# A change to a kernel

A Trainium2 kernel in raw Bass. Each change is traced through the code before it is run; then its result is given, and at the end why.

## The inputs

From the reference program:

~~~python
D_MODEL = 1024
BATCH = 1
SEQ = 256
DEPTH = 2
N_EVEN = (DEPTH + 1) // 2
N_ODD = DEPTH // 2
EPS = 1e-6
LRU_WIDTH = D_MODEL // 2
LRU_BLOCKS = 8
LRU_BLOCK = LRU_WIDTH // LRU_BLOCKS
CONV_W = 4
LRU_C = 8.0
FOX_HEADS = 8
FOX_HEAD_DIM = (D_MODEL // 2) // FOX_HEADS
FOX_WIDTH = FOX_HEADS * FOX_HEAD_DIM
Q_BLOCK = 128
EVEN_SPLITS = [LRU_WIDTH, 2 * LRU_WIDTH, 2 * LRU_WIDTH + FOX_WIDTH, 2 * LRU_WIDTH + 2 * FOX_WIDTH, 2 * LRU_WIDTH + 3 * FOX_WIDTH]
EVEN_IN = 2 * LRU_WIDTH + 3 * FOX_WIDTH + FOX_HEADS
GLA_HEADS = 4
GLA_DK = (D_MODEL // 2) // GLA_HEADS
GLA_DV = D_MODEL // GLA_HEADS
GLA_RANK = 16
GLA_TAU = 16.0
GLA_CHUNK = 64
GLA_KW = GLA_HEADS * GLA_DK
GLA_VW = GLA_HEADS * GLA_DV
ODD_SPLITS = [GLA_KW, 2 * GLA_KW, 2 * GLA_KW + GLA_VW, 2 * GLA_KW + 2 * GLA_VW]
ODD_IN = 2 * GLA_KW + 2 * GLA_VW + GLA_RANK
D_FF = 2816
N_EXPERTS = 8
TOP_K = 2
D_FF_EXPERT = 3584
N_MIXERS = 4
GROUP_W = D_MODEL // N_MIXERS
HEAD_DIM = 64
FFN_RESID = 0.5
SC_WIDTH = 3
def setup_inputs(seed=0):
    out = dict(first_inputs(seed))
    for name, value in second_inputs(seed + 1).items():
        if name != "x":
            out[name + "_2"] = value
    return out
def setup_inputs(seed=0):
    import zlib
    import numpy as np
    out = dict(_drawn_inputs(seed))
    spreads = {}
    factors = {'ev_ga_b': 8.0,
     'ev_gx_b': 8.0,
     'ev_f_b': 84.68,
     'od_gate_b': 8.159,
     'rk_k_a_2': 32.498,
     'od_head_norm': 2.757}
    for name, (base, spread) in spreads.items():
        noise = np.random.default_rng([zlib.crc32(name.encode()), seed]).standard_normal(out[name].shape)
        drawn = base * np.exp(spread * noise) if base else spread * noise
        out[name] = __import__('jax').numpy.asarray(drawn.astype(out[name].dtype))
    for name, factor in factors.items():
        out[name] = (out[name] * factor).astype(out[name].dtype)
    return out
~~~

## The kernel

This version passes the check below. Parts that the changes do not touch are left out, as marked.

~~~python
import math
from contextlib import ExitStack
import concourse.bass as bass
from concourse import mybir
F32 = mybir.dt.float32
F32R = mybir.dt.float32r
ALU = mybir.AluOpType
ACT = mybir.ActivationFunctionType
AX = mybir.AxisListType
P = 128
S = 256
TT = S // P
D = 1024
KT = D // P
F_DENSE = 2816 // P
NE = 8
GW = 512
GROUPS = 3584 // GW
RING = 6
LEAD = 3
EPS = 1e-6
# ... lines 22 to 25 left out
ARENA_W = 19696
# ... lines 27 to 46 left out
def build(nc, A, out):
    ctx = ExitStack()
    with ctx:
# ... lines 50 to 80 left out
        MOE = phase("moe", groups=NE * GROUPS, w1=A["od_exp_w1"][0], w3=A["od_exp_w3"][0], w2=A["od_exp_w2"][0])
# ... lines 82 to 102 left out
        XHI, XLO = X2[:, :, 0, :], X2[:, :, 1, :]
        H = sb("h", [P, TT, D])
# ... lines 105 to 118 left out
        IOTA = sb("iota", [P, P])
        ROWS = sb("rows", [P, 3, P])
        COLS = sb("cols", [P, 3, P])
        GBC = sb("gbc", [P, 2, D])
        STAT = sb("stat", [P, 84])
        ARENA_AT = -(-nc.sbuf_base // 32) * 32
        ARENA = sb("arena", [P, ARENA_W])
        HN = ARENA[:, ARENA_W - 2 * D:].rearrange("p (t d) -> p t d", t=TT)
# ... lines 127 to 144 left out
        BANKS = ctx.enter_context(nc.psum_tensor("bank", [P, 8, 512], F32))
        BANK = [BANKS[:, i, :] for i in range(8)]
        YB = [[BANK[4 + 2 * t + h] for h in range(2)] for t in range(TT)]
        YT = [BANKS[:, 4 + 2 * t:6 + 2 * t, :].rearrange("p a b -> p (a b)") for t in range(TT)]
        TURNED, TURNED_LOW, TURNED_MID = (4, 5, 6, 7), (4, 5, 0, 1), (4, 5, 2, 3)
        DIAG = HID[:, :, 0:P]
# ... lines 151 to 159 stand in the diff
        nab_ready gexp_ready bcum_ready bexp_ready kdec_ready kstp_ready
# ... lines 161 to 171 left out
        gbc_full = [sem(f"gbc_full{i}") for i in range(2)]
# ... lines 173 to 213 left out
        def col(name, i=0):
            if name == "norm_mix0":
                return FIRST_COLS[:, i:i + 1]
            tile, r = row_at[name]
            return COLS[:, tile, r + i:r + i + 1]
# ... lines 219 to 261 left out
        GATES = c(TT, NE)
        LOGITS, TOP, EQ1, EQ2 = c(TT, NE), c(TT, NE), c(TT, NE), c(TT, NE)
        GSM = c(TT, 8)
        SDEC = c(4, 4)
        ON = ARENA[:, MOE_OVER:MOE_OVER + 2 * D].rearrange("p (t d) -> p t d", t=TT)
        MSK, POS = c(TT, NE), c(TT, NE)
        FLAG = c(8)
        FLAG_I = FLAG[0:1, 0:1].bitcast(mybir.dt.int32)
# ... lines 270 to 276 left out
        XG = [[rounded(f"xg{b}{part}", KT, 2 * P) for part in ("hi", "lo")] for b in range(2)]
        PSEL = rounded("psel", TT, NE, P)
        PSELT = rounded("pselt", NE, S)
        YEH, YEL = rounded("yeh", D), rounded("yel", D)
        HNH, HNL = ([part[:, 4 * t:4 * t + 4, :] for t in range(TT)] for part in (XHI, XLO))
# ... lines 282 to 323 left out
        G, YSQ = c(2, S), c(2, S)
# ... lines 325 to 332 left out
        def quarters(ap):
            return ap.rearrange("p (a b) -> p a b", a=4)
        block = ctx.enter_context(nc.Block())
        def order(eng, name):
            n = [0]
            def step(ins):
                n[0] += 1
                ins.then_inc(s[name], 1)
                return n[0]
            def link(ins):
                eng.wait_ge(s[name], step(ins))
            link.step = step
            return link
# ... lines 346 to 349 left out
        def _(sp):
# ... lines 351 to 363 left out
            for ph in plan:
# ... lines 365 to 386 left out
                else:
# ... lines 388 to 397 left out
                    with sp.Fori(1, F // 2) as i:
# ... lines 399 to 402 left out
                        load(b + 5, (c0 + 10) % RING, rows(w2, (2 * i) * P))
                    load(c0 + 3 * F - 1, (c0 + 3 * F - 1) % RING, rows(w2, (F - 1) * P))
# ... lines 405 to 411 stand in the diff
        N_LOADS = len(row_loads) + 16 + 1
        @block.gpsimd
        def _(pool):
            link = order(pool, "pool_order")
            def select(t, op, fill_, pattern, base, cm):
                link(nc.gpsimd.affine_select(out=t, in_=t, compare_op=op, fill=fill_, base=base, pattern=pattern,
                                             channel_multiplier=cm))
# ... lines 419 to 461 left out
            for lv in range(6):
                half = 1 << lv
# ... lines 464 to 466 left out
                for c in range(2):
                    part = view[64 * c:64 * c + 64, :, 1, :]
# ... lines 469 to 472 left out
            for i, g in enumerate(gbc_list):
                if i >= 2:
                    pool.wait_ge(s["gbc_used"], i - 1)
                pool.dma_start(GBC[:, i % 2, :], g.rearrange("(a n) -> a n", a=1).broadcast_to([P, D]))\
                    .then_inc(gbc_full[i % 2], 16)
                if i == 0:
                    pool.wait_ge(s["mixer_done"], 1)
# ... lines 480 to 487 stand in the diff
                                     (SGW[:, :, :], A["sg_w_2"][l].rearrange("h t s -> t h s")),
                                     (SGB[:, :], A["sg_b_2"][l]),
                                     (SGG[:, :], A["sg_ln_w_2"][l:l + 1, :].broadcast_to([P, 256])),
                                     (SGBB[:, :], A["sg_ln_b_2"][l:l + 1, :].broadcast_to([P, 256]))):
                        pool.dma_start(dst, src).then_inc(s["up_in_ready"], 16)
# ... lines 493 to 502 left out
            def nxt(name, by=1):
                n[name] = n.get(name, 0) + by
                return n[name]
            return nxt
        def last_chunk(ph):
            return ph["c0"] + {"out": KT, "ffn": 3 * ph.get("tiles", 0), "moe": 12 * N_GROUPS}[ph["kind"]] - 1
# ... lines 509 to 511 left out
        def _(pe):
# ... lines 513 to 593 left out
            def keep_busy(bank, n):
                for _ in range(n):
                    mm(BANK[bank][:, 0:P], IDENT[:, :], IDENT[:, :], start=True, stop=True)
# ... lines 597 to 616 left out
                down(c_ + 3 * T - 1, cs + 3 * T - 1, t_ + T - 1, (ts + T - 1) % 2, banks, stop=True)
# ... lines 618 to 623 stand in the diff
                        pe.wait_ge(s["m_hidlo"], 2 * prior)
# ... lines 625 to 635 left out
                def down(c_, slot, start=False, stop=False):
                    for j in range(4):
                        pe.wait_ge(s["lo_ready"], c_ + j + 1)
                        wh, wl = WHI[:, (slot + j) % RING, :], WLO[:, (slot + j) % RING, :]
                        for t in range(TT):
                            for a, (x, w) in enumerate(((DHIDHI, wh), (DHIDHI, wl), (DHIDLO, wh))):
                                for h in range(2):
                                    last = mm(YB[t][h][:, :], x[:, t, j * P:(j + 1) * P], w[:, h * 512:(h + 1) * 512],
                                              start=(start and j == 0 and a == 0), stop=(stop and j == 3 and a == 2),
                                              skip_group_check=True)
                        last.then_inc(s["chunk_used"], 1)
                def turn_hidden(n):
                    pe.wait_ge(s["m_hid"], 2 * n + 2)
                    for t in range(TT):
# ... lines 650 to 660 stand in the diff
                        pe.wait_ge(s["m_hidlo"], 2 * G)
                        down(m_chunk(G, 8), m_chunk(G, 8), start=(G == 1))
                    turn_hidden(G)
                with pe.Fori(1, NE) as e:
                    for g in range(GROUPS):
# ... lines 666 to 669 left out
                        turn_hidden(GROUPS * e + g)
                pe.wait_ge(s["m_hidlo"], 2 * N_GROUPS)
# ... lines 672 to 686 stand in the diff
                    mm(bank[:, :], chosen, YEH[:, hs], start=True, stop=False)
                    return mm(bank[:, :], chosen, YEL[:, hs], start=False, stop=True)
                def aux(G, half):
                    e, g = divmod(G, GROUPS)
# ... lines 691 to 696 stand in the diff
                                          PSEL[:, t, 2 * u + el, :].bitcast(F32), IDENT[:, :])
                    elif g in (1, 2):
                        pe.wait_ge(s["aux_free"], naux[0])
                        pe.wait_ge(s["yel_ready"], 2 * e)
# ... lines 701 to 707 stand in the diff
                    naux[0] += 1
                def up_half(G, half):
# ... lines 710 to 712 left out
                    wait(pe, ("m_silu", "m_hid")[half], G - 1)
                    if G and G % (2 * GROUPS) == 0 and half == 0:
                        pe.wait_ge(s["aux_free"], naux[0])
                    bank = BANK[2 * (G % 2) + half]
# ... lines 717 to 724 stand in the diff
                            kt = 2 * j + kk
# ... lines 726 to 752 left out
                def last_down(first):
                    pe.wait_ge(s["m_hidlo"], N_GROUPS)
                    for h in range(2):
                        for j in range(4):
# ... lines 757 to 763 left out
                            if h:
# ... lines 765 to 776 stand in the diff
# ... lines 777 to 793 left out
            def turn_norm():
                keep_busy(3, 10)
                pe.wait_ge(s["h_ready"], nxt("h_ready", 2) - 1)
                keep_busy(3, 5)
                pe.wait_ge(s["ssq_ready"], nxt("ssq_ready", 2) - 1)
                keep_busy(3, 4)
                turn_tiles()
# ... lines 801 to 805 left out
            def turn_sums(banks):
                nxt("ssq_ready", 2)
                h = nxt("h_ready", 2)
                pe.wait_ge(s["h_ready"], h - 1)
                for b in range(4):
                    turn_block(banks, 0, b)
                pe.wait_ge(s["half_ready"], nxt("half_ready"))
                for b in range(4):
                    if b == 2:
                        pe.wait_ge(s["h_ready"], h)
                    turn_block(banks, 1, b).then_inc(s["tp_ready"], 1)
# ... lines 817 to 1052 left out
            def router():
                for kt in range(KT):
                    pe.wait_ge(s["x_ready"], nxt("x_ready"))
                    for a, (w, x) in enumerate(((0, XHI), (1, XHI), (0, XLO))):
                        last = mm(BANK[2][0:NE, 0:S], RTP[w][:, kt, :], x[:, kt, :],
                                  start=(kt == 0 and a == 0), stop=(kt == KT - 1 and a == 2))
                last.then_inc(s["score_ready"], 1)
                pe.wait_ge(s["logit_ready"], 17)
# ... lines 1061 to 1067 stand in the diff
                mm(BANK[0][:, 0:8], UPPER[:, :], MSK[:, 0, :], start=True, stop=True)
                mm(BANK[0][:, 8:16], ONES[:, :], MSK[:, 0, :], start=True, stop=False)
                mm(BANK[0][:, 8:16], UPPER[:, :], MSK[:, 1, :], start=False, stop=True).then_inc(s["pos_mm"], 1)
            def hybrid(l, pr, ou):
# ... lines 1072 to 1301 left out
                for pos, kt in enumerate(MIX_ORDER):
# ... lines 1303 to 1323 left out
                    for t in R(TT):
                        for a, (x, w) in enumerate(((XHI, wh), (XHI, wl), (XLO, wh))):
                            for h in R(2):
                                last = mm(YB[t][h][:, :], x[:, kt, t * P:(t + 1) * P], w[:, h * 512:(h + 1) * 512],
                                          start=(pos == 0 and a == 0), stop=(pos == KT - 1 and a == 2),
                                          skip_group_check=True)
# ... lines 1330 to 1342 left out
            turn_sums(TURNED_MID)
# ... lines 1344 to 1354 stand in the diff
                moe_sparse()
# ... lines 1356 to 1367 left out
        def _(act):
            nxt = counter()
            af = nc.scalar.activation
            top = [0]
# ... lines 1372 to 1376 left out
            def ahead(c_, lead=LEAD, end=N_CHUNKS):
                while top[0] < min(c_ + lead + 1, end):
                    split_hi(top[0], top[0] % RING, words(top[0]))
                    top[0] += 1
            def load_root():
                af(SCRATCH_COL, EPS_COL, ACT.Sqrt)
            def norm():
                for t in range(TT):
                    act.wait_ge(s["h_ready"], nxt("h_ready"))
                    mean_square(t)
            def unrooted_entry(name, banks):
                act.wait_ge(s["h_ready"], nxt("h_ready"))
                mean_square(0, HN[:, 0, :])
                act.wait_ge(s["h_ready"], nxt("h_ready"))
                gain(name, banks)
                mean_square(1, HN[:, 0, :])
# ... lines 1393 to 1404 left out
            def gain(name, banks=TURNED):
                for b in range(4):
                    act.wait_ge(s["tp_ready"], nxt("tp_ready"))
                    for j in range(2):
                        kt = 2 * b + j
                        af(XHI[:, kt, :], BANK[banks[b]][:, j * S:(j + 1) * S], ACT.Copy, scale=col(name, kt))\
                            .then_inc(s["xhi_ready"], 1)
# ... lines 1412 to 1459 left out
            def moe_dense():
# ... lines 1461 to 1466 left out
                def turned(n):
                    for t in range(TT):
                        act.wait_ge(s["d_tp"], 2 * n + t + 1)
                        nc.scalar.copy(DHIDHI[:, t, :], BANK[t][:, :]).then_inc(s["m_hidhi"], 1)
                act.wait_ge(s["hnl_ready"], TT)
                for b in range(4):
                    act.wait_ge(s["m_tp"], b + 1)
                    for j in range(2):
# ... lines 1475 to 1481 stand in the diff
                        if i == 7:
# ... lines 1483 to 1499 left out
            def moe_sparse():
                naux = [0]
                def aux(G, half):
                    e, g = divmod(G, GROUPS)
                    u = 2 * (g - 1) + half
                    if g in (1, 2):
                        naux[0] += 1
                        if e == 0:
                            act.wait_ge(s["aux_mm"], naux[0])
                            nc.scalar.copy(PSELT[:, 2 * u:2 * u + 2, :],
# ... lines 1510 to 1520 stand in the diff
                def group(G, i):
                    if i == 1:
                        aux(G, 0)
                    if i == 3:
                        act.wait_ge(s["chunk_used"], m_chunk(G, 3) + 1)
                        wait(act, "m_hid", G)
# ... lines 1527 to 1531 left out
                def expert_out(e, used):
# ... lines 1533 to 1543 stand in the diff
                        ahead(m_chunk(G, i), LEAD, end)
                        group(G, i)
                    if G and G % GROUPS == 0:
                        expert_out(G // GROUPS - 1, m_chunk(G, 11) + 1)
# ... lines 1548 to 1554 stand in the diff
            def post(ph):
                for t in range(TT):
                    if t < TT - 1:
                        act.wait_ge(s["y_ready"], ph["y"])
# ... lines 1559 to 1624 left out
                def copy(v):
                    t = v % 2
                    act.wait_ge(s["probt_ready"], v + 1)
                    wait(act, "pv_ready", v - 1)
                    bank = BANK[4 + t] if v < 8 else BANK[1]
                    nc.scalar.copy(PT[:, t, 0:t + 1, :], bank[:, 0:(t + 1) * P].rearrange("p (b q) -> p b q", b=t + 1))\
                        .then_inc(s["probt_copied"], 1)
# ... lines 1632 to 1676 left out
            def odd_mixer(pr, ou):
# ... lines 1678 to 1724 left out
                def squares(t):
                    for h in range(4):
                        b = ((4, 5), (0, 1))[t][h // 2]
                        af(HN[:, t, h * 256:(h + 1) * 256], BANK[b][:, (h % 2) * 256:(h % 2 + 1) * 256], ACT.Square,
                           scale=256 ** -0.5, accum_out=STAT[:, 8 + 4 * t + h:9 + 4 * t + h]).then_inc(s["o_ssq"], 1)
# ... lines 1730 to 1749 left out
            def gain_part(name, b):
                act.wait_ge(s["tp_ready"], nxt("tp_ready"))
                for j in range(2):
# ... lines 1753 to 1765 stand in the diff
                def last_of(u):
# ... lines 1767 to 1881 left out
            act.wait_ge(s["first_ready"], 1)
# ... lines 1883 to 1885 left out
# ... lines 1886 to 1896 stand in the diff
# ... lines 1897 to 1919 left out
        def _(dve):
# ... lines 1921 to 1924 left out
            def mark(name):
                marks[0] += 1
                V_.memset(STAT[:, 63 + marks[0]:64 + marks[0]], 0.0).then_inc(s[name], 1)
# ... lines 1928 to 1931 left out
            def ahead(c_, lead=LEAD, end=N_CHUNKS):
                while top[0] < min(c_ + lead + 1, end):
                    dve.wait_ge(s["hi_ready"], top[0] + 1)
                    split_lo(top[0] % RING, words(top[0]))
                    top[0] += 1
# ... lines 1937 to 1956 left out
            def inverse_root(root, at, half, whole, between=None):
                x, y, h, c_ = (STAT[:, at + 2 * i:at + 2 * i + 1] for i in range(4))
                link(V_.reciprocal(y, root))
                link(V_.tensor_scalar(h, y, x, y, ALU.mult, ALU.mult))
                made = link.step(V_.tensor_scalar(c_, h, -half, whole, ALU.mult, ALU.add))
                if between:
                    between()
                dve.wait_ge(s["dve_order"], made)
                return y, c_
            def ffn_roots(again=False):
                for t in range(TT):
# ... lines 1968 to 1971 left out
                    if again:
                        link(V_.scalar_tensor_tensor(ROOT_D[t], y, c_, ROOT[t], ALU.mult, ALU.mult))
                        V_.tensor_copy(ROOT[t], ROOT_D[t]).then_inc(s["diag_ready"], 1)
                        V_.tensor_scalar(ROOT_D[t], ROOT_D[t], D ** -0.5, None, ALU.mult)
# ... lines 1976 to 1990 stand in the diff
                    for j in range(2):
                        kt = 2 * b + j
                        V_.scalar_tensor_tensor(XLO[:, kt, :], BANK[banks[b]][:, j * S:(j + 1) * S], col(name, kt),
                                                XHI[:, kt, :].bitcast(F32), ALU.mult, ALU.subtract)\
                            .then_inc(s["x_ready"], 1)
            def ffn(ph, m=0, T=None, n=S, begun=False):
# ... lines 1997 to 2009 left out
                    V_.tensor_tensor(GATE[:, qb, :], GATE[:, qb, :], RX, ALU.mult).then_inc(s["gate_ready"], 1)
# ... lines 2011 to 2027 left out
                V_.tensor_copy(RX, BANK[4][:, 0:S]).then_inc(s["rx_made"], 1)
# ... lines 2029 to 2045 left out
                for j in (T - 2, T - 1):
# ... lines 2047 to 2049 left out
                    split(3 * j + 4, m)
# ... lines 2051 to 2056 stand in the diff
                        dve.wait_ge(s["m_silu"], 2 * n + t + 1)
                        V_.scalar_tensor_tensor(DHID[:, t, :], DSIL[:, t, :], gate(t), BANK[2 + t][:, :], ALU.mult,
                                                ALU.mult).then_inc(s["m_hid"], 1)
                def turned(n):
                    for t in range(TT):
                        dve.wait_ge(s["m_hidhi"], 2 * n + t + 1)
# ... lines 2063 to 2073 stand in the diff
                        if i == 7:
                            hidden(G, lambda t: GATES[:, t, 0:1])
# ... lines 2076 to 2089 left out
                    ahead(m_chunk(N_GROUPS, i))
# ... lines 2091 to 2100 stand in the diff
                                                   ALU.mult, ALU.add)
                def aux(G, half):
                    e, g = divmod(G, GROUPS)
                    u = 2 * (g - 1) + half
                    if g in (1, 2):
                        naux[0] += 1
                        if e:
                            dve.wait_ge(s["aux_mm"], naux[0])
# ... lines 2109 to 2129 stand in the diff
                        dve.wait_ge(s["chunk_used"], m_chunk(G, 7) + 1)
                        V_.tensor_tensor(HIDG, SILG, BANK[2 * (G % 2) + 1][:, :], ALU.mult).then_inc(s["m_hid"], 1)
                def expert_out(e):
                    for h in range(2):
                        dve.wait_ge(s["yeh_ready"], 2 * e + h + 1)
# ... lines 2135 to 2141 stand in the diff
                        ahead(m_chunk(G, i), LEAD, end)
# ... lines 2143 to 2191 left out
                        V_.tensor_tensor(HN[:, t, hs], YB[t][h][:, :], GBC[:, gi, hs], ALU.mult)                            .then_inc(s["y_gained"], 1)
# ... lines 2193 to 2233 left out
                V_.tensor_copy(COLS[:, 0, :], BANK[6][:, 0:P]).then_inc(s["cols_ready"], 1)
# ... lines 2235 to 2239 left out
                V_.scalar_tensor_tensor(SPN[:, :], SPX[:, :], -1.0, SPX[:, :], ALU.mult, ALU.min).then_inc(s["spx_ready"], 1)
# ... lines 2241 to 2304 left out
                V_.tensor_tensor(colr("norm_final", KT), colr("norm_final", KT), colr("ffn1_pre0", KT), ALU.mult)
# ... lines 2306 to 2378 left out
                V_.tensor_copy(RX, BANK[4][:, 0:S]).then_inc(s["rx_made"], 1)
                dve.wait_ge(s["rx_made"], nxt("rx_made"))
                dve.wait_ge(s["bank_free"], q0 + 1)
                V_.tensor_tensor(LRT[:, :], LRT[:, :], RX[0:16, :], ALU.mult).then_inc(s["lrt_ready"], 1)
# ... lines 2383 to 2478 left out
            def router():
                def spread(x):
                    return x.rearrange("p (a b) -> p a b", b=1).broadcast_to([P, TT, NE])
                def choose(chosen, m):
                    link(V_.tensor_reduce(GSM[:, :, m], LOGITS, AX.X, ALU.max))
                    link(V_.tensor_tensor(TOP, LOGITS, spread(GSM[:, :, m]), ALU.is_equal))
                    link(V_.scalar_tensor_tensor(TOP, IOTA[:, 0:NE].rearrange("p (a b) -> p a b", a=1)
                                                 .broadcast_to([P, TT, NE]), -float(NE), TOP, ALU.add, ALU.mult))
                    link(V_.tensor_reduce(GSM[:, :, 6], TOP, AX.X, ALU.min))
# ... lines 2488 to 2536 stand in the diff
                R = range
# ... lines 2538 to 2802 left out
            V_.tensor_copy(FIRST_COLS, BANK[0][:, 0:KT]).then_inc(s["first_ready"], 1)
# ... lines 2804 to 2814 left out
# ... lines 2815 to 2826 stand in the diff
            gi = gains_wait()
            for t in range(TT):
                dve.wait_ge(s["ssq_ready"], nxt("ssq_ready"))
                link(V_.tensor_scalar(STAT[:, 36 + t:37 + t], STAT[:, t:t + 1], EPS, None, ALU.add))
                dve.wait_ge(s["root_of_ssq"], nxt("root_of_ssq"))
# ... lines 2832 to 2880 left out
~~~

## The check

Each version is built for the chip and then run in the instruction-level simulator with its race detector on. The run must end, and the outputs must be finite and agree with the reference within bounds. A version can fail by a data race, a semaphore race, a deadlock, NaN or inf, wrong values, a read of memory that it has not written, or a refusal by the build. The simulator fills memory that was never written with NaN and refuses most reads of bytes that still belong to an earlier tile.

## Change 1, to the kernel above

~~~diff
--- before.py
+++ after.py
@@ -151,9 +151,9 @@
         EPS_COL, SCRATCH_COL = STAT[:, 60:61], STAT[:, 61:62]
         ROOT, ROOT_D = ([STAT[:, at + t:at + t + 1] for t in range(TT)] for at in (2, 76))
         names = """hi_ready lo_ready chunk_used bank_free silu_ready hidhi_made
-        hid_ready half_ready gate_lo gate_sum gate_ready up_lo rx_mm rx_made lrt_ready hid_made h_ready y_ready ssq_ready root_of_ssq y_ssq y_gained y_mean root_of_y diag_ready tp_ready xhi_ready x_ready ident_ready first_tp first_ready consts_ready cols_tp cols_ready
+        hid_ready half_ready gate_lo gate_sum gate_ready up_lo rx_mm rx_made row_root gate_order lrt_ready hid_made h_ready y_ready ssq_ready root_of_ssq y_ssq y_gained y_mean root_of_y diag_ready tp_ready xhi_ready x_ready ident_ready first_tp first_ready consts_ready cols_tp cols_ready
         loads_done gbc_used dve_order pool_order router_ready msk_ready pos_mm flag_ready
-        hng_ready hnh_ready hnl_ready psel_ready rows_done xgh_ready xgl_ready m_silu m_hid m_tp m_hidhi m_hidlo
+        hnh_ready hnl_ready psel_ready rows_done xgh_ready xgl_ready m_silu m_hid m_tp m_hidhi m_hidlo
         aux_mm aux_free yeh_ready yel_ready last_comb d_tp
         conv_ready gates_mm sig_ready aexp_ready lru_ready evhi_ready pn_ready root_in root_ready spx_ready spe_ready small_ready cum_ready cumev_ready
         score_ready logit_ready prob_ready probt_ready probt_copied pv_ready
@@ -405,7 +405,7 @@
             sp.wait_ge(s["h_ready"], 2 * 11)
             sp.dma_start(out[0].rearrange("(t p) d -> p t d", p=P), H[:, :, :]).then_inc(s["out_done"], 16)
             sp.wait_ge(s["out_done"], 16)
-        gbc_list = [A["norm_ffn"][1], A["norm_final"]]
+        gbc_list = [A["norm_final"]]
         for l in range(2):
             gbc_list += [A["ffn1_post_g_2"][l], A["mix_post_g_2"][l], A["ffn2_post_g_2"][l]]
         FIRST_LOADS = sum(tile == 0 for tile, _ in row_at.values()) + 16 + 1
@@ -480,8 +480,8 @@
                     pool.dma_start(GW2[:, :], A["od_gate_w2"][0]).then_inc(s["router_ready"], 16)
                     pool.dma_start(RT[:, :, :], A["od_router"][0].rearrange("(k p) e -> p k e", p=P))\
                         .then_inc(s["router_ready"], 16)
-                if i in (2, 5):
-                    l = (i - 2) // 3
+                if i in (1, 4):
+                    l = (i - 1) // 3
                     pool.wait_ge(s["mixer_done"], 2 + l)
                     for dst, src in ((UPW[0:32, :], A["rk_w_up_2"][l]), (UPW[32:64, :], A["rk_a_up_2"][l]),
                                      (UPW[64:128, :], A["rk_g_up_2"][l]),
@@ -618,6 +618,24 @@
             def halves(c_):
                 return (WHI[:, c_ % RING, :].rearrange("p (k n) -> p k n", k=2),
                         WLO[:, c_ % RING, :].rearrange("p (k n) -> p k n", k=2))
+            def gather(bank, p, u, q, a, start):
+                kt, src = 2 * u + q, (HNH, HNL)[a]
+                for t in range(TT):
+                    last = mm(bank[:, q * S:(q + 1) * S], src[t][:, kt // 2, kt % 2 * P:(kt % 2 + 1) * P],
+                              PSEL[:, t, 2 * p:2 * p + 2, :].rearrange("p a b -> p (a b)"),
+                              start=(start and t == 0), stop=(a == 1 and t == TT - 1), skip_group_check=True)
+                return last
+            def first_gather():
+                pe.wait_ge(s["hnh_ready"], TT)
+                pe.wait_ge(s["psel_ready"], 1)
+                for a in range(2):
+                    if a:
+                        pe.wait_ge(s["hnl_ready"], TT)
+                    for u in range(4):
+                        for q in range(2):
+                            last = gather(BANK[4 + u], 0, u, q, a, a == 0 and q == 0)
+                        if a:
+                            last.then_inc(s["rows_done"], 1)
             def moe_dense():
                 def up(c_, slot, prior):
                     if not (isinstance(prior, int) and prior == 0):
@@ -650,11 +668,12 @@
                         for j in range(4):
                             last = tr(BANK[t][:, j * P:(j + 1) * P], DHID[:, t, j * P:(j + 1) * P], IDENT[:, :])
                         last.then_inc(s["d_tp"], 1)
+                pe.wait_ge(s["xgl_ready"], KT)
                 for t in range(TT):
                     for last in turn_t(t):
                         if t == TT - 1:
                             last.then_inc(s["m_tp"], 1)
-                pe.wait_ge(s["xgl_ready"], KT)
+                pe.wait_ge(s["xgl_ready"], 2 * KT)
                 for G in range(GROUPS):
                     up(m_chunk(G, 0), m_chunk(G, 0), G)
                     if G:
@@ -672,15 +691,6 @@
                 down(m_chunk(N_GROUPS, 0), m_chunk(N_GROUPS, 0), stop=True)
             def moe_sparse():
                 naux = [0]
-                def gather_pair(bank, p, u):
-                    src, part = (HNH, HNL)[u // 4], u % 4
-                    for q in range(2):
-                        kt = 2 * part + q
-                        for t in range(TT):
-                            last = mm(bank[:, q * S:(q + 1) * S], src[t][:, kt // 2, kt % 2 * P:(kt % 2 + 1) * P],
-                                      PSEL[:, t, 2 * p:2 * p + 2, :].rearrange("p a b -> p (a b)"),
-                                      start=(t == 0), stop=(t == TT - 1))
-                    return last
                 def combine(bank, e, t, h):
                     hs = slice(h * 512, (h + 1) * 512)
                     chosen = PSELT[:, e, t * P:(t + 1) * P]
@@ -691,6 +701,7 @@
                     u = 2 * (g - 1) + half
                     if g in (1, 2) and e == 0:
                         wait(pe, "aux_free", naux[0])
+                        pe.wait_ge(s["psel_ready"], 2)
                         for el in range(2):
                             for t in range(TT):
                                 last = tr(BANK[7][:, (2 * el + t) * P:(2 * el + t + 1) * P],
@@ -701,7 +712,8 @@
                         last = combine(BANK[7], e - 1, u // 2, u % 2)
                     elif g >= 3 and e % 2 == 1 and e < NE - 1:
                         pe.wait_ge(s["aux_free"], naux[0])
-                        last = gather_pair(BANK[7], (e + 1) // 2, u - 4)
+                        for a in range(2):
+                            last = gather(BANK[7], (e + 1) // 2, g - 3, half, a, a == 0)
                     else:
                         return
                     last.then_inc(s["aux_mm"], 1)
@@ -717,8 +729,8 @@
                     for j in range(4):
                         c_ = m_chunk(G, 4 * half + j)
                         if G == 0 and half == 0:
-                            pe.wait_ge(s["xgh_ready"], j + 1)
-                            pe.wait_ge(s["xgl_ready"], j + 1)
+                            pe.wait_ge(s["xgh_ready"], 2 * j + 2)
+                            pe.wait_ge(s["xgl_ready"], 2 * j + 2)
                         pe.wait_ge(s["lo_ready"], c_ + 1)
                         wh, wl = halves(c_)
                         for kk in range(2):
@@ -765,12 +777,6 @@
                                 last.then_inc(s["chunk_used"], 1)
                         if h == 0:
                             last.then_inc(s["rows_done"], 1)
-                pe.wait_ge(s["psel_ready"], 1)
-                pe.wait_ge(s["hnh_ready"], TT)
-                for u in range(8):
-                    if u == 4:
-                        pe.wait_ge(s["hnl_ready"], TT)
-                    gather_pair(BANK[u], 0, u).then_inc(s["rows_done"], 1)
                 for G in range(N_GROUPS):
                     up_half(G, 0)
                     if G:
@@ -1061,7 +1067,7 @@
                 for t in range(TT):
                     last = tr(BANK[3][:, t * NE:(t + 1) * NE], LOGT[:, t * P:(t + 1) * P], IDENT[0:NE, 0:NE])
                 last.then_inc(s["score_ready"], 1)
-                keep_busy(7, 8)
+                keep_busy(7, 12)
                 pe.wait_ge(s["msk_ready"], 1)
                 mm(BANK[1][:, 16:24], ONES[:, :], MSK[:, 0, :], start=True, stop=False)
                 mm(BANK[1][:, 16:24], ONES[:, :], MSK[:, 1, :], start=False, stop=True).then_inc(s["pos_mm"], 1)
@@ -1344,11 +1350,13 @@
             nxt("xhi_ready", KT)
             odd_mixer(OD_PROJ, OD_OUT)
             nxt("xhi_ready", KT)
-            nxt("half_ready")
-            turn_norm()
+            turn_sums(TURNED_LOW)
+            nxt("xhi_ready", KT)
             router()
             pe.wait_ge(s["flag_ready"], 1)
             crowded = pe.value_load(FLAG_I, min_val=0, max_val=1)
+            keep_busy(3, 10)
+            first_gather()
             with pe.If(crowded):
                 moe_dense()
             with pe.Else():
@@ -1475,7 +1483,7 @@
                         kt = 2 * b + j
                         af(XHI[:, kt, :], BANK[4 + b][:, j * S:(j + 1) * S], ACT.Copy, scale=col("norm_ffn1", kt))\
                             .then_inc(s["xgh_ready"], 1)
-                top[0] = MOE["c0"] + LEAD
+                top[0] = MOE["c0"] + RING
                 for G in range(GROUPS):
                     for i in range(12 if G else 8):
                         ahead(m_chunk(G, i))
@@ -1510,11 +1518,8 @@
                                            BANK[7][:, :].rearrange("p (e n) -> p e n", e=2)).then_inc(s["aux_free"], 1)
                     elif g >= 3 and e % 2 == 1 and e < NE - 1:
                         naux[0] += 1
-                        if u < 8:
-                            act.wait_ge(s["aux_mm"], naux[0])
-                            nc.scalar.copy(XG[((e + 1) // 2) % 2][0][:, 2 * (u - 4):2 * (u - 4) + 2, :],
-                                           BANK[7][:, :].rearrange("p (k n) -> p k n", k=2))\
-                                .then_inc(s["aux_free"], 1)
+                        act.wait_ge(s["aux_mm"], naux[0])
+                        gathered_hi(XG[((e + 1) // 2) % 2][0], BANK[7], 2 * (g - 3) + half).then_inc(s["xgh_ready"], 1)
                 def hidden_hi(G):
                     act.wait_ge(s["m_tp"], G + 1)
                     nc.scalar.copy(HIDGHI, BANK[6][:, :]).then_inc(s["m_hidhi"], 1)
@@ -1533,11 +1538,7 @@
                     act.wait_ge(s["chunk_used"], used)
                     for h in range(2):
                         nc.scalar.copy(YEH[:, h * 512:(h + 1) * 512], BANK[4 + h][:, :]).then_inc(s["yeh_ready"], 1)
-                top[0] = MOE["c0"] + LEAD
-                for u in range(4):
-                    act.wait_ge(s["rows_done"], u + 1)
-                    nc.scalar.copy(XG[0][0][:, 2 * u:2 * u + 2, :],
-                                   BANK[u][:, :].rearrange("p (k n) -> p k n", k=2)).then_inc(s["xgh_ready"], 1)
+                top[0] = MOE["c0"] + RING
                 end = MOE["c0"] + 12 * N_GROUPS + LEAD
                 for G in range(N_GROUPS):
                     for i in range(12 if G else 8):
@@ -1548,7 +1549,7 @@
                 hidden_hi(N_GROUPS - 1)
                 for i in range(3):
                     ahead(m_chunk(N_GROUPS, i), LEAD, end)
-                act.wait_ge(s["rows_done"], 9)
+                act.wait_ge(s["rows_done"], 5)
                 nc.scalar.copy(YEH[:, 0:512], BANK[4][:, :]).then_inc(s["yeh_ready"], 1)
                 act.wait_ge(s["chunk_used"], m_chunk(N_GROUPS, 3) + 1)
                 nc.scalar.copy(YEH[:, 512:1024], BANK[5][:, :]).then_inc(s["yeh_ready"], 1)
@@ -1753,13 +1754,22 @@
                     kt = 2 * b + j
                     af(XHI[:, kt, :], BANK[b][:, j * S:(j + 1) * S], ACT.Copy, scale=col(name, kt))\
                         .then_inc(s["xhi_ready"], 1)
+            def gathered_hi(dst, bank, kt):
+                return af(dst[:, kt, :], bank[:, kt % 2 * S:(kt % 2 + 1) * S], ACT.Copy, scale=col("norm_ffn1", kt))
             def router():
                 act.wait_ge(s["score_ready"], 17)
                 for t in range(TT):
-                    act.wait_ge(s["hng_ready"], t + 1)
-                    nc.scalar.copy(HNH[t], quarters(HN[:, t, :])).then_inc(s["hnh_ready"], 1)
+                    act.wait_ge(s["row_root"], t + 1)
+                    af(HNH[t], quarters(H[:, t, :]), ACT.Copy, scale=ROOT[t]).then_inc(s["hnh_ready"], 1)
+                ahead(MOE["c0"], RING - 1)
                 act.wait_ge(s["spx_ready"], 2)
                 af(GSM[:, :, 2], GSM[:, :, 1], ACT.Exp).then_inc(s["spe_ready"], 1)
+                act.wait_ge(s["flag_ready"], 1)
+                crowded = act.value_load(FLAG_I, min_val=0, max_val=1)
+                for kt in range(KT):
+                    act.wait_ge(s["rows_done"], kt // 2 + 1)
+                    gathered_hi(XG[0][0], BANK[4 + kt // 2], kt).then_inc(s["xgh_ready"], 1)
+                return crowded
             def hybrid(l, pr, ou):
                 R = range
                 c0, q0, oc = pr["c0"], pr["q0"], ou["c0"]
@@ -1886,11 +1896,8 @@
             ffn(EV_FFN)
             unrooted_entry("norm_mix1", TURNED_MID)
             odd_mixer(OD_PROJ, OD_OUT)
-            norm()
-            gain("norm_ffn1")
-            router()
-            act.wait_ge(s["flag_ready"], 1)
-            crowded = act.value_load(FLAG_I, min_val=0, max_val=1)
+            unrooted_entry("norm_ffn1", TURNED_LOW)
+            crowded = router()
             with act.If(crowded):
                 moe_dense()
             with act.Else():
@@ -1976,15 +1983,19 @@
                     else:
                         V_.tensor_tensor(ROOT[t], y, c_, ALU.mult).then_inc(s["diag_ready"], 1)
                         link(V_.tensor_scalar(ROOT_D[t], y, c_, D ** -0.5, ALU.mult, ALU.mult))
-            def norm(keep=False):
+            def row_root(t):
+                dve.wait_ge(s["ssq_ready"], nxt("ssq_ready"))
+                link(V_.tensor_scalar(STAT[:, 36 + t:37 + t], STAT[:, t:t + 1], EPS, None, ALU.add))
+                dve.wait_ge(s["root_of_ssq"], nxt("root_of_ssq"))
+                y, c_ = inverse_root(STAT[:, 34 + t:35 + t], 36 + t, 0.5, 1.5)
+                V_.tensor_tensor(ROOT[t], y, c_, ALU.mult).then_inc(s["row_root"], 1)
+            def norm():
                 for t in range(TT):
                     dve.wait_ge(s["ssq_ready"], nxt("ssq_ready"))
                     link(V_.tensor_scalar(STAT[:, 36 + t:37 + t], STAT[:, t:t + 1], EPS, None, ALU.add))
                     dve.wait_ge(s["root_of_ssq"], nxt("root_of_ssq"))
                     y, c_ = inverse_root(STAT[:, 34 + t:35 + t], 36 + t, 0.5, 1.5)
                     V_.tensor_scalar(DIAG[:, t, :], IDENT[:, :], y, c_, ALU.mult, ALU.mult).then_inc(s["diag_ready"], 1)
-                    if keep:
-                        link(V_.tensor_tensor(STAT[:, 2 + t:3 + t], y, c_, ALU.mult))
             def gain(name, banks=TURNED):
                 for b in range(4):
                     dve.wait_ge(s["xhi_ready"], nxt("xhi_ready", 2))
@@ -2051,6 +2062,28 @@
                     hidden(j, m)
                 split(3 * T + 2, m)
                 top[0] = min(cs + 3 * ph["tiles"] + LEAD, N_CHUNKS)
+            def gathered_lo(parts, bank, kt):
+                return V_.scalar_tensor_tensor(parts[1][:, kt, :], bank[:, kt % 2 * S:(kt % 2 + 1) * S],
+                                               col("norm_ffn1", kt), parts[0][:, kt, :].bitcast(F32),
+                                               ALU.mult, ALU.subtract)
+            def select(experts):
+                n = experts.stop - experts.start
+                for t in range(TT):
+                    last = V_.tensor_tensor(PSEL[:, t, experts, :],
+                                            IOTA[:, :].rearrange("p (a b) -> p a b", a=1).broadcast_to([P, n, P]),
+                                            POS[:, t, experts].rearrange("p (a b) -> p a b", b=1).broadcast_to([P, n, P]),
+                                            ALU.is_equal)
+                last.then_inc(s["psel_ready"], 1)
+            def gates():
+                link = order(dve, "gate_order")
+                dve.wait_ge(s["spe_ready"], 2)
+                link(V_.tensor_scalar(GSM[:, :, 3], GSM[:, :, 2], 1.0, None, ALU.add))
+                link(V_.reciprocal(GSM[:, :, 4], GSM[:, :, 3]))
+                link(V_.tensor_tensor(GSM[:, :, 5], GSM[:, :, 2], GSM[:, :, 4], ALU.mult))
+                for t in range(TT):
+                    link(V_.tensor_scalar(GATES[:, t, :], EQ1[:, t, :], GSM[:, t, 4:5], None, ALU.mult))
+                    link(V_.scalar_tensor_tensor(GATES[:, t, :], EQ2[:, t, :], GSM[:, t, 5:6], GATES[:, t, :],
+                                                 ALU.mult, ALU.add))
             def moe_dense():
                 def hidden(n, gate):
                     for t in range(TT):
@@ -2063,11 +2096,12 @@
                         V_.tensor_tensor(DHIDLO[:, t, :], BANK[t][:, :], DHIDHI[:, t, :].bitcast(F32), ALU.subtract)\
                             .then_inc(s["m_hidlo"], 1)
                 for kt in range(KT):
-                    dve.wait_ge(s["xgh_ready"], 2 * (kt // 2) + 2)
+                    dve.wait_ge(s["xgh_ready"], KT + 2 * (kt // 2) + 2)
                     V_.scalar_tensor_tensor(XLO[:, kt, :], BANK[4 + kt // 2][:, (kt % 2) * S:(kt % 2 + 1) * S],
                                             col("norm_ffn1", kt), XHI[:, kt, :].bitcast(F32), ALU.mult, ALU.subtract)\
                         .then_inc(s["xgl_ready"], 1)
-                top[0] = MOE["c0"] + LEAD
+                gates()
+                top[0] = MOE["c0"] + RING
                 for G in range(GROUPS):
                     for i in range(12 if G else 8):
                         ahead(m_chunk(G, i))
@@ -2091,10 +2125,6 @@
                 residual(MOE)
             def moe_sparse():
                 naux = [0]
-                for u in range(4):
-                    dve.wait_ge(s["rows_done"], u + 5)
-                    V_.tensor_copy(XG[0][1][:, 2 * u:2 * u + 2, :],
-                                   BANK[4 + u][:, :].rearrange("p (k n) -> p k n", k=2)).then_inc(s["xgl_ready"], 1)
                 def add_expert(bank, e, t, h):
                     hs = slice(h * 512, (h + 1) * 512)
                     return V_.scalar_tensor_tensor(H[:, t, hs], bank[:, :], GATES[:, t, e:e + 1], H[:, t, hs],
@@ -2109,21 +2139,24 @@
                             add_expert(BANK[7], e - 1, u // 2, u % 2).then_inc(s["aux_free"], 1)
                     elif g >= 3 and e % 2 == 1 and e < NE - 1:
                         naux[0] += 1
-                        if u >= 8:
-                            dve.wait_ge(s["aux_mm"], naux[0])
-                            V_.tensor_copy(XG[((e + 1) // 2) % 2][1][:, 2 * (u - 8):2 * (u - 8) + 2, :],
-                                           BANK[7][:, :].rearrange("p (k n) -> p k n", k=2))\
-                                .then_inc(s["aux_free"], 1)
+                        kt = 2 * (g - 3) + half
+                        dve.wait_ge(s["xgh_ready"], KT * (e + 1) // 2 + kt + 1)
+                        gathered_lo(XG[((e + 1) // 2) % 2], BANK[7], kt).then_inc(s["aux_free"], 1)
                 def hidden_lo(G):
                     dve.wait_ge(s["m_hidhi"], G + 1)
                     V_.tensor_tensor(HIDGLO, BANK[6][:, :], HIDGHI.bitcast(F32), ALU.subtract)\
                         .then_inc(s["m_hidlo"], 1)
                 def group(G, i):
-                    if i == 1:
+                    gathers = G % GROUPS >= 3
+                    if i == (2 if gathers else 1):
                         aux(G, 0)
+                    if G == 0 and i == 0:
+                        select(slice(2, NE))
+                    if G == 0 and i == 3:
+                        gates()
                     if i == 3 and G:
                         hidden_lo(G - 1)
-                    if i == 5:
+                    if i == (6 if gathers else 5):
                         aux(G, 1)
                     if i == 7:
                         dve.wait_ge(s["m_silu"], G + 1)
@@ -2135,7 +2168,7 @@
                         V_.tensor_tensor(YEL[:, h * 512:(h + 1) * 512], BANK[4 + h][:, :],
                                          YEH[:, h * 512:(h + 1) * 512].bitcast(F32), ALU.subtract)\
                             .then_inc(s["yel_ready"], 1)
-                top[0] = MOE["c0"] + LEAD
+                top[0] = MOE["c0"] + RING
                 end = MOE["c0"] + 12 * N_GROUPS + LEAD
                 for G in range(N_GROUPS):
                     for i in range(12 if G else 8):
@@ -2488,49 +2521,43 @@
                     link(V_.tensor_tensor(chosen, TOP, spread(GSM[:, :, 6]), ALU.is_equal))
                 def lo_rows(t):
                     dve.wait_ge(s["hnh_ready"], t + 1)
-                    V_.tensor_tensor(HNL[t], quarters(HN[:, t, :]), HNH[t].bitcast(F32), ALU.subtract)\
-                        .then_inc(s["hnl_ready"], 1)
+                    V_.scalar_tensor_tensor(HNL[t], quarters(H[:, t, :]), ROOT[t], HNH[t].bitcast(F32), ALU.mult,
+                                            ALU.subtract).then_inc(s["hnl_ready"], 1)
                 dve.wait_ge(s["score_ready"], 17)
                 V_.tensor_copy(LOGT[:, :], BANK[2][0:NE, 0:S]).then_inc(s["logit_ready"], 1)
+                row_root(1)
                 dve.wait_ge(s["score_ready"], 18)
                 link(V_.tensor_copy(flat_(LOGITS), BANK[3][:, 0:2 * NE]))
                 choose(EQ1, 0)
                 link(V_.scalar_tensor_tensor(LOGITS, EQ1, NEG, LOGITS, ALU.mult, ALU.add))
                 choose(EQ2, 3)
                 V_.tensor_tensor(flat_(MSK), flat_(EQ1), flat_(EQ2), ALU.add).then_inc(s["msk_ready"], 1)
-                V_.tensor_tensor(GSM[:, :, 1], GSM[:, :, 3], GSM[:, :, 0], ALU.subtract).then_inc(s["spx_ready"], 1)
+                dve.wait_ge(s["row_root"], TT)
+                link(V_.tensor_tensor(GSM[:, :, 1], GSM[:, :, 3], GSM[:, :, 0], ALU.subtract))
+                V_.tensor_tensor(GSM[:, :, 1], GSM[:, :, 1], STAT[:, 2:2 + TT], ALU.mult).then_inc(s["spx_ready"], 1)
                 dve.wait_ge(s["pos_mm"], 1)
                 link(V_.tensor_reduce(FLAG[:, 1:2], BANK[1][:, 16:24], AX.X, ALU.max))
                 V_.tensor_scalar(FLAG[:, 0:1].bitcast(mybir.dt.int32), FLAG[:, 1:2], float(P) + 0.5, None, ALU.is_gt)\
                     .then_inc(s["flag_ready"], 1)
+                lo_rows(0)
                 dve.wait_ge(s["msk_ready"], 1)
                 dve.wait_ge(s["pos_mm"], 2)
                 link(V_.tensor_tensor(flat_(POS), BANK[0][:, 0:16], flat_(MSK), ALU.mult))
                 link(V_.tensor_scalar(flat_(POS), flat_(POS), -1.0, None, ALU.add))
-                for t in range(TT):
-                    last = V_.tensor_tensor(PSEL[:, t, :, :],
-                                            IOTA[:, :].rearrange("p (a b) -> p a b", a=1).broadcast_to([P, NE, P]),
-                                            POS[:, t, :].rearrange("p (a b) -> p a b", b=1).broadcast_to([P, NE, P]),
-                                            ALU.is_equal)
-                last.then_inc(s["psel_ready"], 1)
-                for t in range(TT):
-                    lo_rows(t)
-                dve.wait_ge(s["spe_ready"], 2)
-                link(V_.tensor_scalar(GSM[:, :, 3], GSM[:, :, 2], 1.0, None, ALU.add))
-                link(V_.reciprocal(GSM[:, :, 4], GSM[:, :, 3]))
-                link(V_.tensor_tensor(GSM[:, :, 5], GSM[:, :, 2], GSM[:, :, 4], ALU.mult))
-                for t in range(TT):
-                    link(V_.tensor_scalar(GATES[:, t, :], EQ1[:, t, :], GSM[:, t, 4:5], None, ALU.mult))
-                    link(V_.scalar_tensor_tensor(GATES[:, t, :], EQ2[:, t, :], GSM[:, t, 5:6], GATES[:, t, :],
-                                                 ALU.mult, ALU.add))
+                select(slice(0, 2))
+                lo_rows(1)
+                for i in range(2):
+                    ahead(MOE["c0"] + i)
                 dve.wait_ge(s["flag_ready"], 1)
                 crowded = dve.value_load(FLAG_I, min_val=0, max_val=1)
+                for kt in range(KT):
+                    dve.wait_ge(s["xgh_ready"], kt // 2 * 2 + 2)
+                    gathered_lo(XG[0], BANK[4 + kt // 2], kt).then_inc(s["xgl_ready"], 1)
+                ahead(MOE["c0"] + 2)
                 with dve.If(crowded):
                     moe_dense()
                 with dve.Else():
                     moe_sparse()
-                ngbc[0] += 1
-                mark("gbc_used")
             def bcast(t_, n):
                 return t_.rearrange("p (a b) -> p a b", a=1).broadcast_to([P, n, t_.shape[1]])
             def hybrid(l, pr, ou):
@@ -2815,12 +2842,8 @@
             gain("norm_mix1", TURNED_MID)
             odd_mixer(OD_PROJ, OD_OUT)
             residual(OD_OUT)
-            norm(keep=True)
-            dve.wait_ge(gbc_full[0], 16)
-            for t in range(TT):
-                V_.scalar_tensor_tensor(HN[:, t, :], H[:, t, :], STAT[:, 2 + t:3 + t], GBC[:, 0, :], ALU.mult,
-                                        ALU.mult).then_inc(s["hng_ready"], 1)
-            gain("norm_ffn1")
+            row_root(0)
+            gain("norm_ffn1", TURNED_LOW)
             router()
             gain("norm_final")
             ahead(m_chunk(N_GROUPS, 3))
~~~

### Trace

1. Hunks in order.
- Names: adds `row_root` and `gate_order`, drops `hng_ready`.
- `gbc_list` loses `norm_ffn[1]`; the Pool trigger moves from `i in (2, 5)` to `(1, 4)`.
- PE: new `gather` and `first_gather` on banks 4-7. Dense waits become `xgl_ready` 8, then 16. The aux gather goes per half bank. Sparse start waits are `2*j+2`. `keep_busy(7, 12)`. `turn_norm` becomes `turn_sums(TURNED_LOW)`.
- ACT: `top[0]` becomes c0+RING, `gathered_hi` is added, HNH comes from H times ROOT, `rows_done` 9 becomes 5, and the entry is `unrooted_entry`.
- DVE: `row_root`, `gathered_lo`, `select`, `gates`, later aux positions, HNL from H times ROOT, GSM scaled by STAT 2:4, early `ahead` calls, and the last `gbc_used` mark of the router removed.

2. Unrooted entry. ACT takes h_ready, runs mean_square(0), takes h_ready, runs gain, then mean_square(1). PE `turn_sums` writes bank 4, 5, 0, 1 blocks. Tile 0 freed YB banks 4 and 5 by `h-1`; `half_ready`, formerly skipped with `nxt`, is now consumed. DVE `row_root(0)` needs only ssq of tile 0; `row_root(1)` comes after LOGT. mean_square(1) needs nothing from DVE that follows `row_root(1)`, so there is no cycle. The `diag_ready` count drops on producer and presumably on consumer together. The body of `turn_tiles` is left out, so the added `nxt("xhi_ready", KT)` cannot be fully matched; it repeats the pattern after the other `turn_sums`.

3. Is routing by unnormalised rows still right? Each token's logits are scaled by one positive number, so the top two stay. The gap is multiplied by `STAT[:, 2:2 + TT]`, which is ROOT, after `wait_ge(row_root, TT)`. `link` orders the in-place product behind the subtraction. Shapes are [P,2] on both sides.

4. HNH overlays XHI. ACT writes it after `score_ready` 17, which the last router matmul raises after all x_ready waits. PE and DVE reads of X are then finished. It reads ROOT[t] behind `row_root` t+1. HNL overlays XLO and follows `hnh_ready` t+1. ACT Copy with a per-partition scale is the form `gain` already uses.

5. First gather. Can the missing start flag on q=1 add stale data? For u=0: a=0, q=0, t=0 has start and clears the 2 KiB bank's bits. q=1 then finds clear bits and overwrites; t=1 and a=1 accumulate. The Trainium skill's PSUM page describes exactly this one-start idiom for disjoint columns. `rows_done` rises to 1..4 after a=1, so ACT reads bank 4 while PE writes bank 5. DVE waits `kt // 2 * 2 + 2`, so both ACT reads of that bank are over: kt=0 waits 2, kt=7 waits 8. Bank sharing is closed.

6. Earlier contents of those banks: `keep_busy(7, 12)` is PE's own, tile 1's bank 7 was read before h_ready, and gain's reads of 4 and 5 precede x_ready. Bank 3 `keep_busy` follows msk_ready, after DVE copied the logits.

7. Cycle at the branch? PE needs hnh 2, psel 1, hnl 2. DVE gives lo_rows(0), select(0:2), lo_rows(1), then `ahead`, which waits only for `hi_ready`. ACT splits hi through c0+5 before spx. Those slots held c0-3 to c0-1, which PE finished before score_ready 17. DVE splits 3, 4, and 5 later. With `top[0]` at c0+6, the first new chunk is 6 at i=3, as formerly. No cycle.

8. Sparse start. `up_half(0, 0)` waits xgh and xgl 2, 4, 6, 8. After 8, banks 4-7 are free for down and aux. Banks 0 and 1 were read before psel_ready and flag_ready, both waited by PE.

9. PSEL for experts 2-7 is written at G=0, i=0. PE reads them in the e=0 transposes after `psel_ready` 2; PE's reads of 0:2 are disjoint. POS is never rewritten in the printed lines.

10. Aux gather, e=1: g=3..6 and half 0, 1 give kt 0..7. ACT raises xgh to 9..16; DVE waits `8*2//2 + kt + 1` = 9..16. e=3 gives 17..24, e=5 gives 25..32. Each half restarts bank 7, but PE waits `aux_free` first, which DVE raises after its read, itself after ACT's. Old half-0 values are consumed by then. The count per aux stays one. XG buffer is 1 for p=1, then 0 for p=2 when experts 0 and 1 are finished. PE's aux_free wait at G=14 covers hi too, through xgh_ready.

11. DVE now waits at i=2 and 6. Both stay before hidden_lo (i=3) and hidden (i=7); ACT's aux(G,0) is at i=1. Lo chunks already reach i+3, so PE reaches its gather.

12. `gates` restarts `gate_order` from zero in each branch, yet only one branch runs. It waits spe_ready 2. In the sparse branch GATES is first used at e=1. `rows_done` totals 4+1=5, matching ACT's last wait.

13. Removed waits: gbc_full and the used mark. norm_final now takes slot 0, matching ngbc from 0; i=2 waits gbc_used 1, raised after norm_final's gains. The loads of UPW, SGW and others lose the `gbc_used` wait and rest on `mixer_done` 2. Do they overlay MoE buffers? Their allocation is left out; a race is possible but not shown.

14. Dense: `turn_t` is left out. If it multiplies by DIAG, no `norm()` now fills DIAG for this row, and crowded inputs would come out wrong. That branch runs only when an expert has more than 128 of 256 tokens, against a mean of 64. Its waits, xgl 8 before banks 4-7 are reused and xgh 8+2.. for XLO, are consistent.

15. Weighing: every printed count and bank order closes. Open places are the early UPW loads, the hidden xhi count and the dense DIAG. The riskiest new access is the shared half-bank gather in bank 7, closed by `pe.wait_ge(s["aux_free"], naux[0])` and DVE's xgh_ready wait. The forecast is a pass, with a data race from the early loads as the main alternative.

Verdict before the run: it passes the check (chance of passing: 68 in 100).

### Result

The version passed the check.

## Why change 1 passed

A near version failed with a data race:

~~~text
PsumBankConflict: PSUM bank conflict (core 0): DVE READ(bank) and the earlier Activation READ(bank) both use PSUM bank 4, partitions 0-31, and nothing orders them: the earlier instruction is Activation instruction #378 and engine DVE is only synchronized with Activation instructions through #377.
Prior Instruction I-16510 : ACT Activation wait:S[rows_done]>=1 out=[dt.float32r@xg0hi_56_set+256:[[2048, 128], [1, 256]]] in=[dt.float32@bank_set+2304:[[4096, 128], [1, 256]], 0, dt.float32@cols_set+41:[[384, 128], [1, 1]], 0] func=ActivationFunctionType.Copy  update:S[xgh_ready]++1
[cut]
~~~

From that version to this one:

~~~diff
--- before.py
+++ after.py
@@ -2552,5 +2552,5 @@
                 crowded = dve.value_load(FLAG_I, min_val=0, max_val=1)
                 for kt in range(KT):
-                    dve.wait_ge(s["xgh_ready"], kt + 1)
+                    dve.wait_ge(s["xgh_ready"], kt // 2 * 2 + 2)
                     gathered_lo(XG[0], BANK[4 + kt // 2], kt).then_inc(s["xgl_ready"], 1)
                 ahead(MOE["c0"] + 2)
~~~

The tightest place is the first gather. Each of banks 4-7 holds two `kt` halves, and ACT and DVE both read each bank. Neither half has its own bank, so disjoint columns do not protect it: the PSUM page counts two engines on one bank and quadrant as a collision, reads against reads included.

The line that holds is `dve.wait_ge(s["xgh_ready"], kt // 2 * 2 + 2)`. DVE waits 2, 2, 4, 4, 6, 6, 8, 8, so both ACT reads of a bank are over before DVE's first.

The near version waited `kt + 1`. At `kt` 0 that is 1, which ACT's first copy (likely #377) meets. ACT's #378 reads `bank_set+2304`, which is 4 × 512 + 256: the second half of bank 4. DVE's read was ordered only through #377, hence the conflict. The rule comes from the message and the PSUM page alike.

In `aux`, `KT * (e + 1) // 2 + kt + 1` is enough. Bank 7 then carries one half per round, and PE's `pe.wait_ge(s["aux_free"], naux[0])` delays the next half until DVE has read, so ACT's next read, behind `aux_mm`, comes later still.

On a chip. No chip run of this version is shown, and a pass in the simulator leaves that open.

The trace in hindsight. The forecast was right. Step 5 decided it, testing the waits 2 to 8 against both ACT reads of each bank; step 10 does the same for bank 7. Step 11 is false in "Both stay before hidden_lo (i=3)": for `g >= 3` the second `aux` is at i=6, after `hidden_lo` at i=3 and before `hidden` at i=7; only the one at i=2 precedes both. The pass settles, for the simulator, step 2's doubt about the `xhi_ready` count and, for the MoE arm that ran, step 13's about the early UPW loads. Steps 2, 13 and 14 rested on left-out lines. Step 14's DIAG doubt about `moe_dense` stays open: whether these inputs took that branch is not shown.

To carry over. When a change lets two engines read column halves of one PSUM bank in the same quadrants, check that the second engine's first wait covers the first engine's last read of the whole bank in those quadrants, not just of the same half, unless, as with bank 7 here, the first engine's next read is held back until the second engine has read.
